# A change to a kernel

A Trainium2 kernel in Tile for eight cores. Each change is traced through the code before it is run; then its result is given, and at the end why.

## The reference

~~~python
import jax, jax.numpy as jnp
from jax import lax
import numpy as np
D_MODEL = 2048
BATCH = 1
SEQ = 256
DEPTH = 1
HEAD_DIM = 128
N_HEADS_MOBA = D_MODEL // (2 * HEAD_DIM)
N_HEADS_FOX = D_MODEL // (2 * HEAD_DIM)
MOBA_WIDTH = N_HEADS_MOBA * HEAD_DIM
FOX_WIDTH = N_HEADS_FOX * HEAD_DIM
MOBA_BLOCK = 256
MOBA_TOPK = 3
MOBA_Q_CHUNK = 64
FOX_Q_BLOCK = 128
D_FF = 4 * D_MODEL
RMS_EPS = 1e-6
IN_WIDTHS = (MOBA_WIDTH, MOBA_WIDTH, MOBA_WIDTH,
             FOX_WIDTH, FOX_WIDTH, FOX_WIDTH,
             N_HEADS_FOX,
             D_MODEL, D_MODEL)
D_IN = sum(IN_WIDTHS)
kernel_name = "moba_fox_gated_hybrid_layer"
def rms_norm(x, g):
    xf = x.astype(jnp.float32)
    y = xf * lax.rsqrt(jnp.mean(xf * xf, axis=-1, keepdims=True) + RMS_EPS)
    return (y * g.astype(jnp.float32)).astype(x.dtype)
def split_heads(t, n_heads):
    b, s, _ = t.shape
    return t.reshape(b, s, n_heads, HEAD_DIM).transpose(0, 2, 1, 3)
def merge_heads(t):
    b, h, s, d = t.shape
    return t.transpose(0, 2, 1, 3).reshape(b, s, h * d)
def to_chunks(a, c):
    a = a.reshape(a.shape[:2] + (a.shape[2] // c, c) + a.shape[3:])
    return jnp.moveaxis(a, 2, 0)
def from_chunks(a):
    a = jnp.moveaxis(a, 0, 2)
    return a.reshape(a.shape[:2] + (a.shape[2] * a.shape[3],) + a.shape[4:])
def alibi_slopes(n_heads):
    return jnp.exp2(-8.0 * jnp.arange(1, n_heads + 1, dtype=jnp.float32) / n_heads)
def moba_attention(q, k, v):
    b, h, s, d = q.shape
    s_pad = -(-s // MOBA_BLOCK) * MOBA_BLOCK
    pad = ((0, 0), (0, 0), (0, s_pad - s), (0, 0))
    q, k, v = jnp.pad(q, pad), jnp.pad(k, pad), jnp.pad(v, pad)
    nb = s_pad // MOBA_BLOCK
    n_sel = min(MOBA_TOPK, nb)
    scale = HEAD_DIM ** -0.5
    slopes = alibi_slopes(h)[None, :, None]
    kb = k.reshape(b, h, nb, MOBA_BLOCK, d)
    vb = v.reshape(b, h, nb, MOBA_BLOCK, d)
    kmean = jnp.mean(kb.astype(jnp.float32), axis=3)
    gate = jnp.einsum('bhtd,bhnd->bhtn', q.astype(jnp.float32), kmean)
    q_blk = jnp.arange(s_pad) // MOBA_BLOCK
    past = jnp.arange(nb)[None, :] < q_blk[:, None]
    gate = jnp.where(past, gate, -jnp.inf)
    top_vals, sel = lax.top_k(gate, n_sel)
    valid = jnp.isfinite(top_vals)
    bi = jnp.arange(b)[:, None, None, None]
    hi = jnp.arange(h)[None, :, None, None]
    blk_off = jnp.arange(MOBA_BLOCK)
    def chunk(args):
        ci, qc, selc, validc = args
        q_pos = ci * MOBA_Q_CHUNK + jnp.arange(MOBA_Q_CHUNK)
        own = (ci * MOBA_Q_CHUNK) // MOBA_BLOCK
        k_own = lax.dynamic_index_in_dim(kb, own, axis=2, keepdims=False)
        v_own = lax.dynamic_index_in_dim(vb, own, axis=2, keepdims=False)
        dist_own = (q_pos[:, None] - (own * MOBA_BLOCK + blk_off)[None, :])
        s_own = jnp.einsum('bhcd,bhsd->bhcs', qc, k_own).astype(jnp.float32) * scale
        s_own = s_own - slopes[..., None] * jnp.abs(dist_own).astype(jnp.float32)
        s_own = jnp.where(dist_own >= 0, s_own, -jnp.inf)
        k_sel = kb[bi, hi, selc]
        v_sel = vb[bi, hi, selc]
        s_sel = jnp.einsum('bhcd,bhcjsd->bhcjs', qc, k_sel).astype(jnp.float32) * scale
        sel_pos = selc[..., None] * MOBA_BLOCK + blk_off
        dist_sel = jnp.abs(q_pos[None, None, :, None, None] - sel_pos).astype(jnp.float32)
        s_sel = s_sel - slopes[..., None, None] * dist_sel
        s_sel = jnp.where(validc[..., None], s_sel, -jnp.inf)
        c, j = selc.shape[2], selc.shape[3]
        scores = jnp.concatenate([s_sel.reshape(b, h, c, j * MOBA_BLOCK), s_own], axis=-1)
        p = jax.nn.softmax(scores, axis=-1).astype(v.dtype)
        p_sel = p[..., :j * MOBA_BLOCK].reshape(b, h, c, j, MOBA_BLOCK)
        p_own = p[..., j * MOBA_BLOCK:]
        return (jnp.einsum('bhcjs,bhcjsd->bhcd', p_sel, v_sel)
                + jnp.einsum('bhcs,bhsd->bhcd', p_own, v_own))
    nc = s_pad // MOBA_Q_CHUNK
    out = lax.map(chunk, (jnp.arange(nc), to_chunks(q, MOBA_Q_CHUNK),
                          to_chunks(sel, MOBA_Q_CHUNK), to_chunks(valid, MOBA_Q_CHUNK)))
    return from_chunks(out)[:, :, :s]
def forgetting_attention(q, k, v, f_logit, b_forget):
    b, h, s, d = q.shape
    scale = HEAD_DIM ** -0.5
    log_f = jax.nn.log_sigmoid(f_logit.astype(jnp.float32) + b_forget.astype(jnp.float32))
    c = jnp.cumsum(log_f, axis=1).transpose(0, 2, 1)
    key_pos = jnp.arange(s)
    def chunk(args):
        ci, qc, cq = args
        sc = jnp.einsum('bhcd,bhsd->bhcs', qc, k).astype(jnp.float32) * scale
        sc = sc + cq[..., None] - c[:, :, None, :]
        q_pos = ci * FOX_Q_BLOCK + jnp.arange(FOX_Q_BLOCK)
        sc = jnp.where(q_pos[:, None] >= key_pos[None, :], sc, -jnp.inf)
        p = jax.nn.softmax(sc, axis=-1).astype(v.dtype)
        return jnp.einsum('bhcs,bhsd->bhcd', p, v)
    nc = s // FOX_Q_BLOCK
    cq = c.reshape(b, h, nc, FOX_Q_BLOCK).transpose(2, 0, 1, 3)
    out = lax.map(chunk, (jnp.arange(nc), to_chunks(q, FOX_Q_BLOCK), cq))
    return from_chunks(out)
def setup_float32(seed: int = 0) -> dict:
    key = jax.random.key(0)
    ks = jax.random.split(key, 11)
    f32 = jnp.float32
    def normal(k, shape, scale):
        return jax.random.normal(k, shape, f32) * scale
    return {
        "x": normal(ks[0], (BATCH, SEQ, D_MODEL), 1.0),
        "norm_mix_g": 1.0 + normal(ks[1], (D_MODEL,), 0.02),
        "w_in": normal(ks[2], (D_MODEL, D_IN), D_MODEL ** -0.5),
        "b_forget": 2.0 + normal(ks[3], (N_HEADS_FOX,), 0.5),
        "w_proj_a": normal(ks[4], (MOBA_WIDTH, D_MODEL), MOBA_WIDTH ** -0.5),
        "w_proj_b": normal(ks[5], (FOX_WIDTH, D_MODEL), FOX_WIDTH ** -0.5),
        "w_out": normal(ks[6], (D_MODEL, D_MODEL), D_MODEL ** -0.5),
        "norm_mlp_g": 1.0 + normal(ks[7], (D_MODEL,), 0.02),
        "w_up": normal(ks[8], (D_MODEL, D_FF), D_MODEL ** -0.5),
        "w_down": normal(ks[9], (D_FF, D_MODEL), D_FF ** -0.5),
        "norm_final_g": 1.0 + normal(ks[10], (D_MODEL,), 0.02),
    }
def reference_float32(x, norm_mix_g, w_in, b_forget, w_proj_a, w_proj_b, w_out,
              norm_mlp_g, w_up, w_down, norm_final_g):
    split_idx = list(np.cumsum(IN_WIDTHS)[:-1])
    for _ in range(DEPTH):
        hn = rms_norm(x, norm_mix_g)
        z = hn @ w_in
        q_a, k_a, v_a, q_b, k_b, v_b, f_logit, g_a, g_b = jnp.split(z, split_idx, axis=-1)
        a = moba_attention(split_heads(q_a, N_HEADS_MOBA), split_heads(k_a, N_HEADS_MOBA),
                           split_heads(v_a, N_HEADS_MOBA))
        bfx = forgetting_attention(split_heads(q_b, N_HEADS_FOX), split_heads(k_b, N_HEADS_FOX),
                                   split_heads(v_b, N_HEADS_FOX), f_logit, b_forget)
        a = merge_heads(a) @ w_proj_a
        bfx = merge_heads(bfx) @ w_proj_b
        merged = jax.nn.sigmoid(g_a) * a + jax.nn.sigmoid(g_b) * bfx
        x = x + merged @ w_out
        hm = rms_norm(x, norm_mlp_g)
        x = x + jnp.square(jax.nn.relu(hm @ w_up)) @ w_down
    return rms_norm(x, norm_final_g)
_drawn_inputs = setup_float32
def setup_float32(seed=0):
    import zlib
    import numpy as np
    out = dict(_drawn_inputs(seed))
    spreads = {}
    factors = {'norm_mix_g': 5.752, 'norm_mlp_g': 3.209, 'norm_final_g': 2.87}
    for name, (base, spread) in spreads.items():
        noise = np.random.default_rng([zlib.crc32(name.encode()), seed]).standard_normal(out[name].shape)
        drawn = base * np.exp(spread * noise) if base else spread * noise
        out[name] = __import__('jax').numpy.asarray(drawn.astype(out[name].dtype))
    for name, factor in factors.items():
        out[name] = (out[name] * factor).astype(out[name].dtype)
    return out
def setup_inputs():
    return {k: jnp.asarray(v).astype(jnp.bfloat16) for k, v in setup_float32(0).items()}
def reference(**inputs):
    out = reference_float32(**{k: v.astype(jnp.float32) for k, v in inputs.items()})
    return jax.tree.map(lambda v: v.astype(jnp.bfloat16), out)
~~~

## The kernel

This version passes the check below. Parts that the changes do not touch are left out, as marked.

~~~python
import contextlib
import numpy as np
import ml_dtypes
from concourse import mybir, bass
BF = mybir.dt.bfloat16
F32 = mybir.dt.float32
F32R = mybir.dt.float32r
ALU = mybir.AluOpType
ACT = mybir.ActivationFunctionType
AX = mybir.AxisListType
D = 2048
KT = 16
EPS = 1e-6
# ... lines 14 to 16 left out
def input_shard_spec():
    return {
        "w_proj_a": (None, ALL),
        "w_proj_b": (None, ALL),
        "w_out": (None, ALL),
        "norm_mlp_g": (ALL,),
        "w_up": (None, ALL),
        "w_down": (ALL, None),
# ... lines 25 to 34 stand in the diff
            par[c, 0] = 2.0 ** -(2 * c + 1)
            par[c, 1] = 2.0 ** -(2 * c + 2)
# ... lines 37 to 50 stand in the diff
        tc.sbuf_pool(name="w", bufs=1) as wp,
        tc.sbuf_pool(name="act", bufs=1) as ap,
        tc.sbuf_pool(name="tmp", bufs=2) as tp,
        tc.psum_pool(name="ps", bufs=8) as pp,
        tc.manual_schedule(engines={mybir.EngineType.PE, mybir.EngineType.DVE, mybir.EngineType.Activation, mybir.EngineType.SP}),
    ):
        def bank(name):
            return pp.tile([128, 512], F32, name=name, tag="ps")
# ... lines 59 to 62 left out
        def mark(name, i):
            for inst in held.get(name, ()):
                wait_for(inst, i.ins.name, "exchange first")
        def load(dst, src, after=None, small=False):
            i = nc.sync.dma_start(out=dst, in_=src, allow_slow_non_contiguous=True)
            if small:
                return
            depth = 7 if len(queued) < 18 else 4
            if len(queued) >= depth:
                wait_for(i.ins, queued[-depth].name, "bounded load queue")
            if after:
                held.setdefault(after, []).append(i.ins)
# ... lines 75 to 89 stand in the diff
        xT = ap.tile([128, 8, 256], BF, name="xT")
        xm_src = ap.tile([128, 274], BF, name="xm_src")
        xm_all = ap.tile([128, 8, 274], BF, name="xm_all")
        wq = wp.tile([128, KT, 770], BF, name="wq", tag="wA")
        wg = wp.tile([128, KT, 2, 256], BF, name="wg", tag="wB")
        wpa = wp.tile([128, 8, 256], BF, name="wpa")
        wpb = wp.tile([128, 8, 256], BF, name="wpb")
        wo = wp.tile([128, KT, 256], BF, name="wo")
        wu = wp.tile([128, KT, 1024], BF, name="wu")
        ident = early[:, 0:128]
        tri = early[:, 128:256]
        mask = early[:, 256:384]
        P = nc.gpsimd
        P.memset(ones[:], 1.0)
        P.affine_select(ident, ones[:], pattern=[[-1, 128]], compare_op=ALU.is_equal, fill=0.0, base=0, channel_multiplier=1)
        P.affine_select(tri, ones[:], pattern=[[1, 128]], compare_op=ALU.is_ge, fill=0.0, base=0, channel_multiplier=-1)
        for t in (g_my, g_mlp, prow):
            P.memset(t[:], 0.0)
# ... lines 108 to 117 stand in the diff
        V.memset(warm[:], 1.0)
        epsb = ap.tile([128, 1], F32, name="epsb")
        V.memset(epsb[:], EPS)
        pid_dve = nc.vector.partition_id()
        w3 = w_in[:, :].rearrange("(k p) n -> p k n", p=128)
        xv = x[0, :, :].rearrange("(h p) d -> p h d", p=128)
        def load_x(c, halves=(0, 1)):
            hs = slice(halves[0], halves[-1] + 1)
            load(x_sb[:, hs, c * 512:(c + 1) * 512], xv[:, hs, c * 512:(c + 1) * 512], small=len(halves) == 1)
        def load_w(c, js, after=None):
            ks = slice(4 * c, 4 * c + 4)
            for j in js:
                load(wq[:, ks, j * 256:(j + 1) * 256], w3[:, ks, bass.ds(qoff + j * 1024, 256)], after)
        load_x(0)
        load(gst[0:16, :], ins["norm_mix_g"][:].rearrange("(k p) -> k p", p=128), small=True)
        load_x(1, (0,))
        qoff_act = pid_act * 256 + (pid_act // 4) * 2048
        for j in range(3):
            nc.scalar.dma_start(out=wq[:, 0:4, j * 256:(j + 1) * 256], in_=w3[:, 0:4, bass.ds(qoff_act + j * 1024, 256)])
            if j == 0:
                nc.scalar.dma_start(out=x_my[:], in_=x[0, bass.ds(pid_act // 4 * 128, 128), bass.ds(pid_act % 4 * 256 + 1024, 256)])
        pid_sp = nc.sync.partition_id()
        qoff = pid_sp * 256 + (pid_sp // 4) * 2048
        load(g_my[0:2, :], ins["norm_mix_g"][bass.ds(pid_sp % 4 * 256 + 1024, 256)].rearrange("(k p) -> k p", p=128), small=True)
        load_x(1, (1,))
        load(xm_src[:, 258:274].rearrange("p (k n) -> p k n", n=8),
             w_in[bass.ds(pid_sp * 256, 256), 6144:6152].rearrange("(k p) n -> p k n", p=128), small=True)
# ... lines 145 to 149 left out
        load(prow[0:1, 2:6], par_d[bass.ds(pid_sp, 1), :], small=True)
        load(prow[0:1, 0:2], ins["b_forget"][bass.ds((pid_sp % 4) * 2, 2)].unsqueeze(0), small=True)
        load(g_mlp[0:2, :], ins["norm_mlp_g"][:].rearrange("(k p) -> k p", p=128), small=True)
        load_w(3, (1, 2, 0))
        for j in range(2):
            for c in range(4):
                ks = slice(c * 4, c * 4 + 4)
                load(wg[:, ks, j, :], w3[:, ks, bass.ds(pid_sp * 256 + 6152 + j * 2048, 256)])
        for wt, nm in ((wpa, "w_proj_a"), (wpb, "w_proj_b")):
            for c in range(2):
                ks = slice(c * 4, c * 4 + 4)
                load(wt[:, ks, :], ins[nm][:, :].rearrange("(k p) n -> p k n", p=128)[:, ks, :])
        load(x_own[:], xv[:, :, bass.ds(pid_sp * 256, 256)])
        for c in range(4):
            ks = slice(c * 4, c * 4 + 4)
            load(wo[:, ks, :], ins["w_out"][:, :].rearrange("(k p) n -> p k n", p=128)[:, ks, :],
                 after={1: "o_src0", 3: "o_src1"}.get(c))
        wu3 = ins["w_up"][:, :].rearrange("(r a p) n -> p a r n", a=2, p=128)
        wu4 = wu[:].rearrange("p (r a) n -> p a r n", a=2)
        for c in range(16):
            a, rs, fs = c % 4 // 2, slice(c % 2 * 4, c % 2 * 4 + 4), slice(c // 4 * 256, c // 4 * 256 + 256)
            load(wu4[:, a, rs, fs], wu3[:, a, rs, fs], after={0: "m_src0", 2: "m_src1", 3: "x2_src0", 4: "x2_src1"}.get(c))
        wd3 = ins["w_down"][:, :].rearrange("(k p) n -> p k n", p=128)
        wdA = wp.tile([128, 6, D], BF, name="wdA", tag="wA")
        wdB = wp.tile([128, 2, D], BF, name="wdB", tag="wB")
        wd = [wdA[:, f, :] for f in range(6)] + [wdB[:, f, :] for f in range(2)]
        for n in range(4):
            ns = slice(n * 512, n * 512 + 512)
# ... lines 178 to 203 stand in the diff
            sem_i = [0]
            def gather(dst, src):
                s = cc.sems[sem_i[0]]
# ... lines 207 to 216 stand in the diff
                T.matmul(wps[:, 0:256], lhsT=warm[:, 0:128], rhs=warm[:], start=True, stop=True)
            gT = ap.tile([128, 16], F32, name="gT")
            def gain_cols():
                gps = bank("gps")
                gpsb = gps[:].bitcast(BF)
                T.transpose(gpsb[:, 0:16], gst[0:16, :], early[0:16, 0:16])
                V.tensor_copy(gT[:], gpsb[:, 0:16])
            xm4 = xm_all[:].rearrange("p (h r) f -> p r h f", h=2)
# ... lines 225 to 229 left out
            q_ps, k_ps = bank("q_ps"), bank("k_ps")
            v_ps = [bank("v_ps0"), bank("v_ps1")]
            ss = ap.tile([128, 2, 2], F32, name="ss")
            def x_tiles(kk0):
                tps = bank("tps")
                tpsb = tps[:].bitcast(BF).rearrange("p (k t) -> p k t", t=256)
                for k in range(2):
                    for h in range(2):
                        T.transpose(tpsb[:, k, h * 128:(h + 1) * 128], x_sb[:, h, (kk0 + k) * 128:(kk0 + k + 1) * 128], ident)
                if kk0 == 0:
                    gain_cols()
                for k in range(2):
# ... lines 242 to 244 left out
                    else:
                        S.activation(xT[:, kk, :], tpsb[:, k, :], ACT.Copy, scale=gT[:, kk:kk + 1])
            def x_squares(c):
                for h in range(2):
                    sq = tp.tile([128, 512], BF, name="sq")
                    S.activation(sq[:], x_sb[:, h, c * 512:(c + 1) * 512], ACT.Square, accum_out=ss[:, h, c:c + 1])
# ... lines 251 to 254 left out
            def q_mm(kk, j):
                ps = (q_ps, k_ps)[j]
                for t in range(2):
                    o = j * 256 + t * 128
                    T.matmul(ps[:, t * 256:(t + 1) * 256].rearrange("p (h n) -> p h n", h=2), lhsT=wq[:, kk, o:o + 128], rhs=xt(kk),
                             start=kk == 0 and t == 0, stop=kk == KT - 1, skip_group_check=True)
            def v_mm(kk):
                w = 256 if kk < 4 else 258
                for h in range(2):
                    T.matmul(v_ps[h][:, 0:w], lhsT=xt(kk)[:, h, :], rhs=wq[:, kk, 512:512 + w],
                             start=kk == 0, stop=kk == KT - 1, skip_group_check=True)
            def f_mm(kk):
                for h in range(2):
                    T.matmul(v_ps[h][:, 256:258], lhsT=xt(kk)[:, h, :], rhs=wq[:, kk, 768:770],
                             start=False, stop=False, skip_group_check=True)
# ... lines 270 to 283 left out
            for j in range(2):
                for kk in range(4):
                    q_mm(kk, j)
                if j == 0:
                    mps = bank("mps")
                    mpsb = mps[:].bitcast(BF)
                    for a in range(2):
                        T.transpose(mpsb[:, a * 128:(a + 1) * 128], x_my[:, a * 128:(a + 1) * 128], ident)
                    T.transpose(mpsb[:, 256:384], g_my[:], ident)
# ... lines 293 to 295 left out
                    sqm = tp.tile([128, 256], BF, name="sqm")
                    S.activation(sqm[:], x_my[:], ACT.Square, accum_out=ssm[:])
                    V.tensor_copy(xm_src[:, 256:257], ssm[:])
                    mark("xm_src", V.tensor_tensor(xm_src[:, 257:258], ssm[:], xm_src[:, 256:257], ALU.subtract))
                    gather(xm_all[:], xm_src[:])
# ... lines 301 to 307 left out
            V.tensor_reduce(sst[:], ss[:], axis=AX.X, op=ALU.add)
            wf = wq[:, :, 768:770]
            V.tensor_copy(wf.rearrange("p (r a) f -> p r a f", a=2),
                          xm_all[:, :, 258:274].rearrange("p r (a f) -> p r a f", f=8)[:, :, :, bass.ds(pid_dve % 4 * 2, 2)])
            V.tensor_reduce(ssr[:], xm_all[:, :, 256:258].rearrange("p (h r) a -> p h r a", h=2), axis=AX.XY, op=ALU.add)
            V.tensor_tensor(sst[:], sst[:], ssr[:], ALU.add)
            S.activation(rstd[:], sst[:], ACT.Ln, scale=1.0 / D, bias=epsb[:])
            S.activation(rstd[:], rstd[:], ACT.Exp, scale=-0.5)
# ... lines 316 to 322 left out
            hps = bank("hps")
            hpsb = hps[:].bitcast(BF)
            T.transpose(hpsb[:, 0:128], g_mlp[:], ident)
            pps = bank("pps")
            T.matmul(pps[:, 0:6], lhsT=ones[:], rhs=prow[:], start=True, stop=True)
            V.tensor_copy(gT2[:], hpsb[:, 0:2])
            V.tensor_copy(par[:], pps[:, 0:6])
            r_ps = bank("r_ps")
            for h in range(2):
                T.matmul(r_ps[:, h * 128:(h + 1) * 128], lhsT=rqr[:, h:h + 1].broadcast_to([128, 128]), rhs=identr[:],
# ... lines 333 to 342 left out
            def gate_steps():
                for j, h in ((0, 0), (1, 0), (0, 1), (1, 1)):
                    ps = bank("g_ps")
                    g_ps[j, h] = ps
# ... lines 347 to 352 left out
            def fill(n):
# ... lines 354 to 371 left out
            for h in range(2):
                V.scalar_tensor_tensor(z[:, h, :], v_ps[h][:, 256:258], rstd[:, h:h + 1], par[:, 0:2], ALU.mult, ALU.add)
            S.activation(za[:], z[:], ACT.Abs)
            S.activation(za[:], za[:], ACT.Exp, scale=-1.0)
            S.activation(za[:], za[:], ACT.Ln, bias=1.0)
            V.scalar_tensor_tensor(lt[:], z[:], 0.0, za[:], ALU.min, ALU.subtract)
            V.scalar_tensor_tensor(lf[:], lt[:], par[:, 4:5], slope, ALU.mult, ALU.add)
            for h in range(2):
                S.activation(qT[:, :, h, :], q4[:, :, h, :], ACT.Copy)
            s_ps = [bank("s_ps0"), bank("s_ps1")]
# ... lines 382 to 384 left out
            def bcast(t, h, hd):
                return t[:, h, hd:hd + 1].broadcast_to([128, 128])
            c_ps = bank("c_ps")
            c4 = c_ps[:].rearrange("p (b h j) -> p b h j", b=2, h=2)
            mask2 = mask.unsqueeze(1).broadcast_to([128, 2, 128])
            nb0 = ap.tile([128, 2, 128], F32, name="nb0")
            nb1 = ap.tile([128, 2, 256], F32, name="nb1")
            def decays():
                for b in range(2):
                    for hd in range(2):
                        T.matmul(c4[:, b, hd, :], lhsT=bcast(lf, b, hd), rhs=tri, start=True, stop=True)
            def bias0():
                V.tensor_tensor(nb0[:], c4[:, 0, :, :], mask2, ALU.add)
                S.activation(nb1[:, :, 0:128], c4[:, 0, :, :], ACT.Copy)
            def bias1():
                for hd in range(2):
                    V.scalar_tensor_tensor(nb1[:, hd, 128:256], c4[:, 1, hd, :], nb1[:, hd, 127:128], mask, ALU.add, ALU.add)
            def scores(h):
                n = 128 * (h + 1)
                for hd in range(2):
                    T.matmul(s3[h][:, hd, 0:n], lhsT=qT[:, hd, h, :], rhs=kT[:, hd, 0:h + 1, :].rearrange("p a b -> p (a b)"),
                             start=True, stop=True)
            def softmax(h):
                n = 128 * (h + 1)
                lg = tp.tile([128, 2, 256], F32, name="lg")
                mx = tp.tile([128, 2], F32, name="mx")
                sm = tp.tile([128, 2], F32, name="sm")
                V.scalar_tensor_tensor(lg[:, :, 0:n], s3[h][:, :, 0:n], rq[:, h:h + 1], (nb0, nb1)[h][:], ALU.mult, ALU.add)
                V.tensor_reduce(mx[:], lg[:, :, 0:n], axis=AX.X, op=ALU.max, negate=True)
                for hd in range(2):
                    S.activation(pr[h][:, hd, 0:n], lg[:, hd, 0:n], ACT.Exp, bias=mx[:, hd:hd + 1], accum_out=sm[:, hd:hd + 1])
                return sm
            def normalize(h, sm):
                n = 128 * (h + 1)
                V.reciprocal(sm[:], sm[:])
                for hd in range(2):
                    V.tensor_scalar(pr[h][:, hd, 0:n], pr[h][:, hd, 0:n], sm[:, hd:hd + 1], 0.5, ALU.mult, ALU.mult)
            t_ps = {}
            def transp(h):
                t_ps[h] = bank("t_ps")
                tb = t_ps[h][:].bitcast(BF).rearrange("p (h j q) -> p h j q", h=2, q=128)
                for hd in range(2):
                    for j in range(h + 1):
                        T.transpose(tb[:, hd, j, :], pr[h][:, hd, j * 128:(j + 1) * 128], ident)
                if h == 0:
                    S.activation(pT[h][:, :, 0:1, :], tb[:, :, 0:1, :], ACT.Copy)
                else:
                    V.tensor_copy(pT[h][:], tb[:, :, 0:2, :])
            def pv(h):
                o_ps = bank("o_ps")
                for hd in range(2):
                    for j in range(h + 1):
                        T.matmul(o_ps[:, hd * 128:(hd + 1) * 128], lhsT=vt[:, j, hd * 128:(hd + 1) * 128], rhs=pT[h][:, hd, j, :],
                                 start=j == 0, stop=j == h)
                mark(f"o_src{h}", V.tensor_copy(o_src[h][:], o_ps[:, 0:256]))
                gather(o_all[h][:], o_src[h][:])
            def proj(h):
                p_ps = [[bank(f"p_ps{ab}{t}") for t in range(2)] for ab in range(2)]
                o4 = o_all[h][:].rearrange("p r (a b) -> p (r a) b", b=128)
                tt = [tp.tile([128, 256], F32, name=f"tt{ab}") for ab in range(2)]
                for t in range(2):
                    cs = slice(t * 128, (t + 1) * 128)
                    for ab in range(2):
                        wsb = wpa if ab == 0 else wpb
                        ps = p_ps[ab][t][:, 0:128]
                        for kk in range(8):
                            T.matmul(ps, lhsT=wsb[:, kk, cs], rhs=o4[:, ab * 8 + kk, :], start=kk == 0, stop=kk == 7)
                        V.scalar_tensor_tensor(tt[ab][:, cs], tg[h][ab][:, cs], 1.0, ps, ALU.add, ALU.mult)
                    last = V.tensor_tensor(m_src[h][:, cs], tt[0][:, cs], tt[1][:, cs], ALU.add)
                    if h == 1:
                        gather(m_half[t][:], m_src[h][:, cs])
                mark(f"m_src{h}", last)
                if h == 0:
                    gather(m_all[:], m_src[h][:])
            fill(10)
            decays()
            bias0()
            fill(9)
            scores(0)
            for h in range(2):
                S.activation(vt[:, h, :], v_ps[h][:, 0:256], ACT.Copy, scale=rstd[:, h:h + 1])
            sm0 = softmax(0)
            bias1()
            fill(8)
            scores(1)
            fill(27)
# ... lines 471 to 473 left out
            fill(10)
            pv(0)
            normalize(1, sm1)
            fill(30)
            transp(1)
            gate_out(0, 0)
            fill(11)
            pv(1)
            gate_out(1, 0)
            fill(2)
            proj(0)
            gate_out(0, 1)
            fill(32)
# ... lines 487 to 490 left out
            for h in range(2):
                m4 = m_all[:].rearrange("p r (a b) -> p r a b", b=128)
                w_ps = [bank("w_ps0"), bank("w_ps1")]
                for t in range(2):
                    wps = w_ps[t][:, 0:128]
                    T.matmul(wps, lhsT=x_own[:, h, t * 128:(t + 1) * 128], rhs=ident, start=True, stop=False)
                    for i in range(KT):
                        a, r = i // 8, i % 8
                        T.matmul(wps, lhsT=wo[:, 2 * r + a, t * 128:(t + 1) * 128],
                                 rhs=m4[:, r, a, :] if h == 0 else m_half[a][:, r, :], start=False, stop=i == KT - 1)
                    if t == 0:
                        S.activation(x2_src[h][:, 0:128], wps, ACT.Copy, scale=gT2[:, 0:1])
                    else:
                        mark(f"x2_src{h}", V.tensor_scalar_mul(x2_src[h][:, 128:256], wps, gT2[:, 1:2]))
# ... lines 505 to 525 stand in the diff
                if k0 == 0:
                    h_ps[fq, h] = bank("h_ps")
                ps = h_ps[fq, h]
                for i in range(k0, k1):
                    a, r = i // 8, i % 8
                    for f in range(2):
                        ff = fq * 2 + f
                        T.matmul(ps[:, f * 128:(f + 1) * 128], lhsT=wu[:, 2 * r + a, ff * 128:(ff + 1) * 128],
                                 rhs=x2_half[h][a][:, r, :],
                                 start=i == 0 and f == 0, stop=i == KT - 1, skip_group_check=True)
                if k1 == KT:
                    hr = tp.tile([128, 256], BF, name="hr")
                    S.activation(hr[:], ps[:, 0:256], ACT.Relu)
                    V.tensor_tensor(u[h][:, fq * 2:fq * 2 + 2, :].rearrange("p a b -> p (a b)"), hr[:], hr[:], ALU.mult)
            up(0, 0)
            first.close()
            cc = second.enter_context(tc.collective(replica_groups=groups, shared_outs=[t[:] for t in shared2], sems=11))
            sem_i[0] = 0
            up(0, 1)
            own_rows(0)
            own_rows(1)
            for fq in range(1, 4):
# ... lines 548 to 683 stand in the diff
~~~

## The check

Each version is built for the chip and then run in the instruction-level simulator with its race detector on. The run must end, and the outputs must be finite and agree with the reference within bounds. A version can fail by a data race, a semaphore race, a deadlock, NaN or inf, wrong values, a read of memory that it has not written, or a refusal by the build. The simulator fills memory that was never written with NaN and refuses most reads of bytes that still belong to an earlier tile. Tile gives a tile its slot at its first write; tiles of one tag take their slots in the order in which the code first writes them, while other ready work may be reordered; a deadlock over slots is found when the kernel is built.

## Change 1, to the kernel above

~~~diff
--- before.py
+++ after.py
@@ -25,10 +25,7 @@
     }
 def _consts():
     bf = ml_dtypes.bfloat16
-    p = np.arange(128)
-    base = np.zeros((128, 136), np.float32)
-    base[p, 7 + (p % 16) * 8] = 1.0
-    late = base.astype(bf)
+    pick = np.eye(8).astype(bf)
     par = np.zeros((8, 4), np.float32)
     for c in range(8):
         if c < 4:
@@ -37,14 +34,14 @@
         else:
             par[c, 2] = -1.0
             par[c, 3] = -1.0
-    return late, par.astype(bf)
+    return pick, par.astype(bf)
 def kernel(tc, ins, outs):
     nc = tc.nc
     x = ins["x"]
     w_in = ins["w_in"]
     out = outs[0]
-    late_np, par_np = _consts()
-    late_d = nc.inline_tensor(late_np, name="c_late")
+    pick_np, par_np = _consts()
+    pick_d = nc.inline_tensor(pick_np, name="c_pick")
     par_d = nc.inline_tensor(par_np, name="c_par")
     V, S, T = nc.vector, nc.scalar, nc.tensor
     with (
@@ -75,15 +72,15 @@
             queued.append(i.ins)
         early = ap.tile([128, 384], BF, name="early")
         ones = ap.tile([128, 128], BF, name="ones")
-        grpf = ap.tile([128, 128], F32R, name="grpf")
         identr = ap.tile([128, 128], F32R, name="identr")
-        late = ap.tile([128, 136], BF, name="late")
+        pick = ap.tile([128, 8], BF, name="pick")
         par = ap.tile([128, 6], F32, name="par")
         prow = ap.tile([128, 6], BF, name="prow")
         gst = ap.tile([128, 128], BF, name="gst")
         g_my = ap.tile([128, 128], BF, name="g_my")
         g_mlp = ap.tile([128, 128], BF, name="g_mlp")
         g3 = ap.tile([128, 256], BF, name="g3")
+        g3d = ap.tile([128, 8, 16], BF, name="g3d")
         x_sb = ap.tile([128, 2, D // 2], BF, name="x_sb")
         x_my = ap.tile([128, 256], BF, name="x_my")
         x_own = ap.tile([128, 2, 256], BF, name="x_own")
@@ -108,10 +105,6 @@
         P.memset(mask, 0.0)
         P.affine_select(mask, mask, pattern=[[-1, 128]], compare_op=ALU.is_ge, fill=NEG, base=0, channel_multiplier=1)
         P.affine_select(identr[:], ones[:], pattern=[[-1, 128]], compare_op=ALU.is_equal, fill=0.0, base=0, channel_multiplier=1)
-        g4 = grpf[:].rearrange("p (a b) -> p a b", b=8)
-        P.affine_select(g4, ones[:].rearrange("p (a b) -> p a b", b=8), pattern=[[-8, 16], [0, 8]], compare_op=ALU.is_ge, fill=0.0,
-                        base=0, channel_multiplier=1)
-        P.affine_select(g4, g4, pattern=[[8, 16], [0, 8]], compare_op=ALU.is_ge, fill=0.0, base=7, channel_multiplier=-1)
         nc.scalar.preload_act_table_set("natural_log_exp_and_others")
         pid_act = nc.scalar.partition_id()
         warm = ap.tile([128, 256], BF, name="warm")
@@ -178,26 +171,31 @@
             for c in range(0, 6, 2):
                 load(wdA[:, c:c + 2, ns], wd3[:, c:c + 2, ns])
             load(wdB[:, :, ns], wd3[:, 6:8, ns])
-        load(late[:], late_d[:, :], small=True)
-        load(g3[:], ins["norm_final_g"][:].rearrange("(j c) -> j c", c=256).unsqueeze(0).broadcast_to([16, 8, 256]), small=True)
+        load(pick[:], pick_d[bass.ds(pid_sp, 1), :].broadcast_to([128, 8]), small=True)
+        load(g3[:], ins["norm_final_g"][bass.ds(pid_sp * 256, 256)].unsqueeze(0).broadcast_to([128, 256]), small=True)
+        load(g3d[:], ins["norm_final_g"][:].rearrange("(j c) -> j c", c=256)[:, 240:256].unsqueeze(0).broadcast_to([128, 8, 16]), small=True)
         groups = [list(range(8))]
         o_src = [ap.tile([128, 256], BF, name=f"o_src{h}") for h in range(2)]
-        o_all = [ap.tile([128, 8, 256], BF, name=f"o_all{h}") for h in range(2)]
+        o_all = [ap.tile([128, 8, 256], BF, name=f"o_all{h}", tag=f"fo{h}") for h in range(2)]
         m_src = [ap.tile([128, 256], BF, name=f"m_src{h}") for h in range(2)]
         m_all = ap.tile([128, 8, 256], BF, name="m_all")
         m_half = [ap.tile([128, 8, 128], BF, name=f"m_half{t}") for t in range(2)]
         x2_src = [ap.tile([128, 256], BF, name=f"x2_src{h}") for h in range(2)]
         x2_half = [[ap.tile([128, 8, 128], BF, name=f"x2_half{h}{t}") for t in range(2)] for h in range(2)]
         xr_src = [ap.tile([128, 256], BF, name=f"xr_src{h}") for h in range(2)]
-        xr_own = [ap.tile([128, 256], BF, name=f"xr_own{h}") for h in range(2)]
-        rs_src0 = ap.tile([128, D], BF, name="rsh_src")
+        st = ap.tile([128, 2], F32, name="st")
+        st_all = ap.tile([128, 8, 2], F32, name="st_all")
+        rs_src0 = ap.tile([128, 8, 256], BF, name="rsh_src")
         rs_own0 = ap.tile([128, 8, 256], BF, name="rsh_own")
-        rs_src = [ap.tile([128, 512], BF, name=f"rs_src{n}") for n in range(4)]
-        rs_own = [ap.tile([128, 512], BF, name=f"rs_own{n}") for n in range(4)]
-        f_src = [ap.tile([128, 256], BF, name=f"f_src{h}") for h in range(2)]
-        f_all = [ap.tile([128, 8, 256], BF, name=f"f_all{h}") for h in range(2)]
+        widths = (128, 64, 48)
+        rs_src = [ap.tile([128, 8, w], BF, name=f"rs_src{n}") for n, w in enumerate(widths)]
+        rs_own = [ap.tile([128, 8, w], BF, name=f"rs_own{n}") for n, w in enumerate(widths)]
+        dr_src = [ap.tile([128, 64], BF, name=f"dr_src{n}") for n in range(2)]
+        dr_all = [ap.tile([128, 8, 64], BF, name=f"dr_all{n}") for n in range(2)]
+        f_src = [ap.tile([128, w], BF, name=f"f_src{h}") for h, w in enumerate((260, 244))]
+        f_all = [ap.tile([128, 8, w], BF, name=f"f_all{h}") for h, w in enumerate((260, 244))]
         shared1 = [xm_all] + o_all + [m_all] + m_half + x2_half[0] + x2_half[1]
-        shared2 = xr_own + [rs_own0] + rs_own + f_all
+        shared2 = [st_all, rs_own0] + rs_own + dr_all + f_all
         with contextlib.ExitStack() as second:
             first = contextlib.ExitStack()
             cc = first.enter_context(tc.collective(replica_groups=groups, shared_outs=[t[:] for t in shared1], sems=10))
@@ -207,10 +205,10 @@
                 sem_i[0] += 1
                 inc = cc.remote_dma_broadcast_einops(dst, src, remote_sem=s, repeat="R p f -> S p R f")
                 cc.wait_inc(s, inc, acquire=[dst])
-            def a2a(dst, src, pattern="R (S t) f -> S (R t) f"):
+            def a2a(dst, src):
                 s = cc.sems[sem_i[0]]
                 sem_i[0] += 1
-                inc = cc.remote_dma_broadcast_einops(dst, src, remote_sem=s, rearrange=pattern)
+                inc = cc.remote_dma_broadcast_einops(dst, src, remote_sem=s, rearrange="R p S f -> S p R f")
                 cc.wait_inc(s, inc, acquire=[dst])
             wps = bank("wps")
             for _ in range(10):
@@ -505,21 +503,14 @@
                     gather(x2_half[h][t][:], x2_src[h][:, t * 128:(t + 1) * 128])
                 S.activation(x2r[h][:, 0, :], w_ps[0][:, 0:128], ACT.Copy)
                 V.tensor_copy(x2r[h][:, 1, :], w_ps[1][:, 0:128])
-            xr_sem, xr_inc = [], []
             def own_rows(h):
                 xt_ps = bank("xt_ps")
                 xtb = xt_ps[:].bitcast(BF)
                 for t in range(2):
                     T.transpose(xtb[:, t * 128:(t + 1) * 128], x2r[h][:, t, :], ident)
                 V.tensor_copy(xr_src[h][:], xtb[:, 0:256])
-            def own_send(h):
-                if h == 0:
-                    xr_sem.append(cc.sems[sem_i[0]])
-                    sem_i[0] += 1
-                xr_inc.append(cc.remote_dma_broadcast_einops(xr_own[h][:], xr_src[h][:], remote_sem=xr_sem[0],
-                                                             rearrange="R (S t) f -> S (t R) f"))
-                if h == 1:
-                    cc.wait_inc(xr_sem[0], sum(xr_inc), acquire=[t[:] for t in xr_own])
+                sq = tp.tile([128, 256], BF, name="sq3")
+                S.activation(sq[:], xr_src[h][:], ACT.Square, accum_out=st[:, h:h + 1])
             u = [ap.tile([128, 8, 128], BF, name=f"u{h}") for h in range(2)]
             h_ps = {}
             def up(fq, h, k0=0, k1=KT):
@@ -548,136 +539,131 @@
                 for h in range(2):
                     up(fq, h)
                 if fq == 1:
-                    own_send(0)
-                    own_send(1)
+                    gather(st_all[:], st[:])
             xq = [ap.tile([128, 256], (F32, BF)[h], name=f"xq{h}") for h in range(2)]
+            xqd = ap.tile([128, 8, 16], BF, name="xqd")
             eq = ap.tile([128, 2], F32, name="eq")
-            y_ps = bank("y_ps")
-            def own_stats():
-                sr = tp.tile([128, 2], F32, name="sr")
-                for h in range(2):
-                    sq = tp.tile([128, 256], BF, name="sq3")
-                    S.activation(sq[:], xr_own[h][:], ACT.Square, accum_out=sr[:, h:h + 1])
-                return sr
-            def own_scale(sr):
-                rr_ps = bank("rr_ps")
-                T.matmul(rr_ps[:, 0:2], lhsT=grpf[:], rhs=sr[:].bitcast(F32R), start=True, stop=True)
+            def own_scale():
+                qs = tp.tile([128, 2], F32, name="qs")
                 q = tp.tile([128, 2], F32, name="q")
-                V.tensor_scalar(q[:], rr_ps[:, 0:2], 1.0 / D, EPS, ALU.mult, ALU.add)
+                V.tensor_reduce(qs[:], st_all[:].rearrange("p r h -> p h r"), axis=AX.X, op=ALU.add)
+                V.tensor_scalar(q[:], qs[:], 1.0 / D, EPS, ALU.mult, ALU.add)
                 V.scalar_tensor_tensor(eq[:], q[:], EPS, q[:], ALU.mult, ALU.mult)
                 for h in range(2):
-                    V.tensor_scalar_mul(xq[h][:], xr_own[h][:], q[:, h:h + 1])
-            shared_sem, shared_inc = [], []
-            started = {}
+                    V.tensor_scalar_mul(xq[h][:], xr_src[h][:], q[:, h:h + 1])
+            def own_direct():
+                V.tensor_tensor(xqd[:], xq[1][:, 240:256].unsqueeze(1).broadcast_to([128, 8, 16]),
+                                pick[:].unsqueeze(2).broadcast_to([128, 8, 16]), ALU.mult)
+            wd4 = [w.rearrange("p (j c) -> p j c", c=256) for w in wd]
+            started = []
             def start_down():
                 d_ps = bank("d_ps")
                 for ff in range(2):
-                    T.matmul(d_ps[:], lhsT=u[1][:, ff, :], rhs=wd[ff][:, 0:512], start=ff == 0, stop=False)
-                started[1, 0] = d_ps
-            def down(h, n, mid=None):
-                if h == 1 and n == 3:
-                    for lo, w in ((0, 256), (256, 128), (384, 128)):
-                        d_ps = bank("d_ps")
-                        o = n * 512 + lo
-                        for ff in range(8):
-                            T.matmul(d_ps[:, 0:w], lhsT=u[h][:, ff, :], rhs=wd[ff][:, o:o + w], start=ff == 0, stop=ff == 7)
-                        cs = slice(lo, lo + w)
-                        if lo < 384:
-                            S.activation(rs_src[n][:, cs], d_ps[:, 0:w], ACT.Copy)
-                        else:
-                            mark("rs_last", V.tensor_copy(rs_src[n][:, cs], d_ps[:, 0:w]))
-                        if lo != 256:
-                            cs = slice(256 if lo else 0, 512 if lo else 256)
-                            a2a(rs_own[n][:, cs], rs_src[n][:, cs])
-                    return
-                d_ps = started.pop((h, n), None) or bank("d_ps")
-                for ff in range(2 if (h, n) == (1, 0) else 0, 8):
-                    T.matmul(d_ps[:], lhsT=u[h][:, ff, :], rhs=wd[ff][:, n * 512:(n + 1) * 512], start=ff == 0, stop=ff == 7)
-                    if mid and ff == (5 if h == 0 else 7):
+                    T.matmul(d_ps[:], lhsT=u[1][:, ff, :], rhs=wd4[ff][:, :, 0:64], start=ff == 0, stop=False)
+                started.append(d_ps)
+            def down0(n, mid=None):
+                d_ps = bank("d_ps")
+                for ff in range(8):
+                    T.matmul(d_ps[:], lhsT=u[0][:, ff, :], rhs=wd[ff][:, n * 512:(n + 1) * 512], start=ff == 0, stop=ff == 7)
+                    if mid and ff == 5:
                         mid()
-                dst = rs_src[n][:] if h else rs_src0[:, n * 512:(n + 1) * 512]
-                if n % 2 or (h, n) == (1, 0):
+                dst = rs_src0[:, 2 * n:2 * n + 2, :].rearrange("p j c -> p (j c)")
+                if n % 2:
                     S.activation(dst, d_ps[:], ACT.Copy)
                 else:
                     V.tensor_copy(dst, d_ps[:])
-                if h == 1:
-                    if n == 0:
-                        shared_inc.clear()
-                        shared_sem.clear()
-                        shared_sem.append(cc.sems[sem_i[0]])
-                        sem_i[0] += 1
-                    shared_inc.append(cc.remote_dma_broadcast_einops(rs_own[n][:], rs_src[n][:], remote_sem=shared_sem[0],
-                                                                     rearrange="R (S t) f -> S (R t) f"))
-                    if n == 1:
-                        cc.wait_inc(shared_sem[0], sum(shared_inc), acquire=[rs_own[i][:] for i in (0, 1)])
-                    if n == 2:
-                        cc.wait_inc(shared_sem[0], sum(shared_inc), acquire=[rs_own[2][:], f_all[0][0:96]])
-                        nc.sync.dma_start(out=ov0[0:96], in_=f_all[0][0:96])
-                elif n == 3:
-                    a2a(rs_own0[:], rs_src0[:].rearrange("p (j f) -> p j f", j=8), "R (S t) j f -> S (t j) R f")
-            def reduce_rows(n):
-                for i in range(2):
-                    j = n * 2 + i
-                    T.matmul(y_ps[:, 0:256], lhsT=late[:, 7 - j:135 - j], rhs=rs_own[n][:, i * 256:(i + 1) * 256],
-                             start=j == 0, stop=j == 7)
-                if n == 1:
-                    T.matmul(y_ps[:, 0:256], lhsT=ident, rhs=xq[1][:], start=False, stop=False)
-            def sum_rows():
-                a4 = ap.tile([128, 4, 256], BF, name="a4")
-                a2 = ap.tile([128, 2, 256], BF, name="a2")
-                y0 = ap.tile([128, 256], F32, name="y0")
-                V.tensor_tensor(a4[:], rs_own0[:, 0:4, :], rs_own0[:, 4:8, :], ALU.add)
+                if n == 3:
+                    a2a(rs_own0[:], rs_src0[:])
+            def down1(c0, c1, j0=0, j1=8):
+                nj, w = j1 - j0, c1 - c0
+                d_ps = started.pop() if c0 == 0 else bank("d_ps")
+                ps = d_ps[:, 0:nj * w]
+                for ff in range(2 if c0 == 0 else 0, 8):
+                    T.matmul(ps, lhsT=u[1][:, ff, :], rhs=wd4[ff][:, j0:j1, c0:c1], start=ff == 0, stop=ff == 7)
+                return ps
+            def evac(n, o, w, ps):
+                S.activation(rs_src[n][:, :, o:o + w], ps.rearrange("p (j c) -> p j c", c=w), ACT.Copy)
+            def direct(i):
+                ps = down1(240, 256, 4 * i, 4 * i + 4)
+                V.tensor_tensor(dr_src[i][:], ps, xqd[:, 4 * i:4 * i + 4, :].rearrange("p j c -> p (j c)"), ALU.add)
+                gather(dr_all[i][:], dr_src[i][:])
+            def tree(h, own, cs, fs, zi):
+                w = own.shape[2]
+                a4 = tp.tile([128, 4, w], BF, name="a4")
+                a2 = tp.tile([128, 2, w], BF, name="a2")
+                y = tp.tile([128, w], F32, name="y0")
+                V.tensor_tensor(a4[:], own[:, 0:4, :], own[:, 4:8, :], ALU.add)
                 V.tensor_tensor(a2[:], a4[:, 0:2, :], a4[:, 2:4, :], ALU.add)
-                V.tensor_tensor(y0[:], a2[:, 0, :], xq[0][:], ALU.add)
-                V.tensor_tensor(y0[:], y0[:], a2[:, 1, :], ALU.add)
-                return y0[:]
-            def final_a(y):
-                sq = tp.tile([128, 256], BF, name="sq4")
-                ss_ = tp.tile([128, 1], F32, name="ss4")
-                S.activation(sq[:], y, ACT.Square, accum_out=ss_[:])
-                xg = tp.tile([128, 256], BF, name="xg")
-                V.tensor_tensor(xg[:], y, g3[:], ALU.mult)
-                return xg, ss_
-            def final_b(h, xg, ss_):
-                z_ps = bank("z_ps")
-                T.matmul(z_ps[:, 0:1], lhsT=grpf[:], rhs=ss_[:].bitcast(F32R), start=True, stop=True)
+                V.tensor_tensor(y[:], a2[:, 0, :], xq[h][:, cs], ALU.add)
+                V.tensor_tensor(y[:], y[:], a2[:, 1, :], ALU.add)
+                pack(h, y[:], cs, fs, zi)
+            def pack(h, y, cs, fs, zi):
+                sq = tp.tile([128, 128], BF, name="sq4")
+                S.activation(sq[:, 0:cs.stop - cs.start], y, ACT.Square, accum_out=f_src[h][:].bitcast(F32)[:, zi:zi + 1])
+                V.tensor_tensor(f_src[h][:, fs], y, g3[:, cs], ALU.mult)
+            def sum_senders(ps, own):
+                for r in range(8):
+                    T.matmul(ps, lhsT=ident, rhs=own[:, r, :], start=r == 0, stop=r == 7)
+            def inv_rms(z, bias):
                 r3 = tp.tile([128, 1], F32, name="r3")
-                S.activation(r3[:], z_ps[:, 0:1], ACT.Ln, scale=1.0 / D, bias=eq[:, h:h + 1])
+                S.activation(r3[:], z, ACT.Ln, scale=1.0 / D, bias=bias)
                 S.activation(r3[:], r3[:], ACT.Exp, scale=-0.5)
-                V.tensor_scalar_mul(f_src[h][:], xg[:], r3[:])
-                ov = out[0, h * 128:(h + 1) * 128, :].rearrange("(r t) (j c) -> (t j) r c", t=16, j=8)
-                if h == 0:
-                    f_send()
-                    return
-                for i in range(4):
-                    ps = slice(i * 32, (i + 1) * 32)
-                    gather(f_all[h][ps], f_src[h][ps])
-                for i in range(4):
-                    ps = slice(i * 32, (i + 1) * 32)
-                    (nc.sync if i % 2 == 0 else nc.scalar).dma_start(out=ov[ps], in_=f_all[h][ps])
-            ov0 = out[0, 0:128, :].rearrange("(r t) (j c) -> (t j) r c", t=16, j=8)
-            def f_send():
-                shared_inc.clear()
-                shared_sem.clear()
-                shared_sem.append(cc.sems[sem_i[0]])
-                sem_i[0] += 1
-                for i in range(3):
-                    ps = slice(i * 32, (i + 1) * 32)
-                    shared_inc.append(cc.remote_dma_broadcast_einops(f_all[0][ps], f_src[0][ps], remote_sem=shared_sem[0],
-                                                                     repeat="R p f -> S p R f"))
-            sr = own_stats()
-            down(0, 0)
-            own_scale(sr)
-            down(0, 1)
-            down(0, 2)
-            down(0, 3, mid=start_down)
-            down(1, 0)
-            down(1, 1)
-            fa0 = final_a(sum_rows())
-            down(1, 2, mid=lambda: final_b(0, *fa0))
-            down(1, 3)
-            gather(f_all[0][96:128], f_src[0][96:128])
-            nc.sync.dma_start(out=ov0[96:128], in_=f_all[0][96:128])
+                return r3
+            ov = [out[0, h * 128:(h + 1) * 128, :].rearrange("p (j c) -> p j c", c=256) for h in range(2)]
             for n in range(4):
-                reduce_rows(n)
-            final_b(1, *final_a(y_ps[:, 0:256]))
+                down0(n, mid=start_down if n == 3 else None)
+                if n == 0:
+                    own_scale()
+            evac(0, 0, 64, down1(0, 64))
+            evac(0, 64, 64, down1(64, 128))
+            a2a(rs_own[0][:], rs_src[0][:])
+            own_direct()
+            tree(0, rs_own0[:, :, 0:128], slice(0, 128), slice(0, 128), 128)
+            gather(f_all[0][:, :, 0:128], f_src[0][:, 0:128])
+            tree(0, rs_own0[:, :, 128:256], slice(128, 256), slice(128, 256), 129)
+            gather(f_all[0][:, :, 128:260], f_src[0][:, 128:260])
+            evac(1, 0, 64, down1(128, 192))
+            a2a(rs_own[1][:], rs_src[1][:])
+            tree(1, rs_own[0][:], slice(0, 128), slice(0, 128), 64)
+            gather(f_all[1][:, :, 0:130], f_src[1][:, 0:130])
+            evac(2, 0, 32, down1(192, 224))
+            evac(2, 32, 16, down1(224, 240))
+            a2a(rs_own[2][:], rs_src[2][:])
+            direct(0)
+            direct(1)
+            fo = [ap.tile([128, 8, 256], BF, name=f"fo{h}", tag=f"fo{h}") for h in range(2)]
+            zs = tp.tile([128, 1], F32, name="zs")
+            V.tensor_reduce(zs[:], f_all[0][:].bitcast(F32)[:, :, 128:130], axis=AX.XY, op=ALU.add)
+            r3 = inv_rms(zs[:], eq[:, 0:1])
+            V.tensor_scalar_mul(fo[0][:], f_all[0][:, :, 0:256], r3[:])
+            nc.sync.dma_start(out=ov[0], in_=fo[0][:])
+            y_ps = bank("y_ps")
+            T.matmul(y_ps[:, 0:112], lhsT=ident, rhs=xq[1][:, 128:240], start=True, stop=False)
+            for n, o, w in ((1, 0, 64), (2, 64, 48)):
+                for r in range(8):
+                    T.matmul(y_ps[:, o:o + w], lhsT=ident, rhs=rs_own[n][:, r, :], start=False, stop=r == 7, skip_group_check=True)
+            pack(1, y_ps[:, 0:112], slice(128, 240), slice(130, 242), 121)
+            gather(f_all[1][:, :, 130:244], f_src[1][:, 130:244])
+            yd = [bank("yd0"), bank("yd1")]
+            sd = tp.tile([128, 2], F32, name="sd")
+            for i in range(2):
+                sum_senders(yd[i][:, 0:64], dr_all[i])
+                sq = tp.tile([128, 64], BF, name="sq5")
+                S.activation(sq[:], yd[i][:, 0:64], ACT.Square, accum_out=sd[:, i:i + 1])
+            z3 = tp.tile([128, 3], F32, name="z3")
+            V.tensor_reduce(z3[:, 0:1], f_all[1][:].bitcast(F32)[:, :, 64:65], axis=AX.XY, op=ALU.add)
+            V.tensor_reduce(z3[:, 1:2], sd[:], axis=AX.X, op=ALU.add)
+            V.tensor_reduce(z3[:, 2:3], f_all[1][:].bitcast(F32)[:, :, 121:122], axis=AX.XY, op=ALU.add)
+            zt = tp.tile([128, 1], F32, name="zt")
+            V.tensor_reduce(zt[:], z3[:], axis=AX.X, op=ALU.add)
+            r3 = inv_rms(zt[:], eq[:, 1:2])
+            for i in range(2):
+                js = slice(4 * i, 4 * i + 4)
+                V.scalar_tensor_tensor(fo[1][:, js, 240:256], yd[i][:, 0:64].rearrange("p (j c) -> p j c", c=16), r3[:], g3d[:, js, :],
+                                       ALU.mult, ALU.mult)
+                V.tensor_scalar_mul(fo[1][:, js, 128:240], f_all[1][:, js, 130:242], r3[:])
+                if i == 0:
+                    V.tensor_scalar_mul(fo[1][:, js, 0:128], f_all[1][:, js, 0:128], r3[:])
+                else:
+                    S.activation(fo[1][:, js, 0:128], f_all[1][:, js, 0:128], ACT.Copy, scale=r3[:])
+                (nc.sync, nc.scalar)[i].dma_start(out=ov[1][:, js, :], in_=fo[1][:, js, :])
~~~

### Trace

1. Hunks in order.
   - `_consts`: `late` becomes `pick` (8x8 identity, bf16).
   - Setup: `grpf` and `late` removed; `pick`, `g3d` added; the two Pool selects for `grpf` go.
   - Loads: `pick` row by `pid_sp`; `g3` holds own 256 gains; `g3d` holds columns 240:256 of each block.
   - Tiles: `o_all` gains tag `fo{h}`; `xr_own` goes; `st`, `st_all`, `dr_*` are new; `rs_*` widths 128/64/48; `f_*` widths 260/244; `shared2` is rewritten.
   - `a2a`: pattern `R p S f -> S p R f`.
   - `own_rows`: adds a Square into `st`; `own_send` goes.
   - After `fq == 1`: `gather(st_all[:], st[:])`.
   - Tail: rewritten with `down0`, `down1`, `direct`, `tree`, `pack`, `fo`, `y_ps`, `yd`.

2. Removed names. Do any readers survive? `grpf` was read in `own_scale` and `final_b`, both replaced. `late` was read in `reduce_rows`, gone. `identr` keeps its own select and is still read by `r_ps`. `rs_last` appears in no printed `after=` map, so dropping its `mark` frees no printed load. Left-out lines cannot be checked.

3. Loads. `pick_d[bass.ds(pid_sp, 1), :]` is [1,8], broadcast to [128,8] on SP after `pid_sp` is set; a DMA source may repeat. `norm_final_g` is absent from the printed shard entries, and the old code viewed it as 8x256, so `pid_sp * 256` plus 256 ends at most at 2048. `g3d` takes 8 runs of 16 per partition. All have SBUF destinations with distinct elements.

4. Semaphores of the second collective, `sems=11`, index reset to 0. Uses: `st_all` 0, `rs_own0` 1, `rs_own[0]` 2, `f_all[0]` left 3, right 4, `rs_own[1]` 5, `f_all[1]` left 6, `rs_own[2]` 7, `direct(0)` 8, `direct(1)` 9, `f_all[1]` right 10. That is eleven, with the last index 10. Each transfer has its own semaphore and one `wait_inc`, so no increment can satisfy another transfer's wait. The old shared semaphores are gone. Every destination (`st_all`, `rs_own0`, `rs_own`, `dr_all`, `f_all`) is in `shared2`.

5. Ownership. Old rows were spread over cores; now core c keeps all 128 rows of half h and columns 256c..256c+255. `xr_src[h]` holds precisely that after the transposes. `rs_src0[:, 2n:2n+2, :]` receives columns 512n..512n+511: n=0 gives j 0,1; n=3 gives j 6,7. The exchange sends slab j to core j, stored by sender R; summing over R is right.

6. `st`. Activation writes `st[:, h]` for both halves before the gather. `st_all` is [128,8,2] F32; reducing `p h r` over X gives [128,2] full row squares. `q = mean + eps`, `eq = EPS*q*q`, `xq = x2*q`, as the unnormalised MLP requires. `own_scale` follows `down0(0)`, after the gather in code, and reads the acquired tile.

7. `down1` column runs. (0,64): 8*64=512, continuing the bank that `start_down` opened for ff 0,1; ff runs 2..7, stop at 7. (64,128), (128,192): 512 each. (192,224): 256. (224,240): 128. `direct`: 4*16=64 twice. The sum 64+64+64+32+16+16 is 256. `evac` offsets 0/64, 0, 0/32 fill widths 128, 64, 48 completely before their sends. Could the matmul between `start_down` and its continuation clear the open bank? `down0(3)` uses another live tile, hence another bank; the Trainium skill (PSUM) says a first matmul clears bits only in its own bank and quadrants. Closed.

8. The rhs `wd4[ff][:, :, 0:64]` is three-dimensional while `d_ps[:]` is flat at 512. Is that refused? Counts agree at 512, the moving limit, in the same (j c) order. The printed lines include no matmul with exactly this pairing; they show nothing against it either. It stays a residual builder question.

9. `f_src` packing by bytes. Half 0: 260 bf16 = 520 bytes; data 0:256 ends at byte 512; F32 slots 128, 129 are bytes 512..519. Half 1: data 0:128; slot 64 is bytes 256..259, bf16 128:130; data 130:242; slot 121 is bytes 484..487, bf16 242:244. No overlap, all aligned. Sends 0:128/128:260 and 0:130/130:244 each follow the packs that write those bytes. The later pack on half 1 writes bytes outside the earlier send's source.

10. `direct`. `xqd` is `xq[1][:, 240:256]` times `pick`, nonzero only at j = own core. Each sender's `dr_src` is its partial product plus its own residual; the eight-way sum in `yd` carries every residual once. `sd` thus holds complete squares of 64 columns per i. `z3` adds slot 64, both `sd`, and slot 121 over all r: all 2048 columns, none twice.

11. `y_ps`. The first matmul starts 0:112, setting those bits after clearing the bank; the sixteen adds on 0:64 and 64:112 use `start=False`, so they accumulate. Does the open group matter? The first line lacks `skip_group_check`, the later ones have it; each range ends with `stop` at r=7. `pack` reads from Activation and Vector: Tile serializes two engines on one bank of a tensor. Each Vector instruction has one PSUM input.

12. Slots. `fo[h]` is [128,8,256] bf16, equal to `o_all[h]`. The last reads of `o_all` are `proj` matmuls, long before. Could a peer still write it? Each gather into it had its wait before `proj` read, and each destination is written once. All of `fo[1]`: 240:256, 128:240, 0:128 for js 0:4 and 4:8, before each half's store. Closed.

13. Space per partition, padded to 32 bytes. Removed: about 24,976 (`rs_*` 16,384 with `f_all` 8,192 among them offset partly by what follows). Correcting that grouping: `rs_src`+`rs_own` 8 tiles were 8,192 together, `f_all` 8,192, `f_src` 1,024, `xr_own` 1,024, `a4/a2/y0` 4,096, others about 2,450. Added: about 24,400, including doubled `a4/a2/y0` at 4,096. No growth.

14. Order. Engines run in code order: Vector waits in `tree(0)` for `rs_own0`, sent by every core after `down0(3)`, whose copies precede it. `tree(1)` waits on `rs_own[0]`, sent before. `direct` frees its banks after that. Live banks are few: two `direct` banks, `y_ps`, two `yd`. No core withholds a send that precedes its wait, so no cycle forms.

15. Weighing. No certain fault was met. The riskiest new access is the packed `f_src`/`f_all` F32 view, closed by slots 128, 129, 64 and 121 falling in their gaps; reuse of `o_all` as `fo` is closed by the earlier `proj` reads. Left over are the builder's handling of the three-dimensional moving operand and the mixed group flags. The forecast is a pass.

Verdict before the run: it passes the check (chance of passing: 71 in 100).

### Result

The version produced NaN or inf.

~~~text
concourse.bass_interp.WorkerFailure: Worker process crashed during simulation: 1 (exit code 1), 3 (exit code 1), 5 (exit code 1), 7 (exit code 1)
Worker 1 raised bass_rust.NonfiniteError: f_src0_260 has 1 nan elements, 0.005918560606060606%
(The other workers' errors are in this exception's `raised`, and on stderr.)
~~~

## Trying a fix

The message finds one NaN in `f_src0_260`, the half 0 source. Its percentage is 1/16896, and 16896 is 128 * 132: exactly the bfloat16 send `f_src[0][:, 128:260]`. `pack` writes finite F32 sums of squares into F32 slots 128 and 129, but the new `gather` reads each as two bfloat16 elements. The low half of an F32 holds arbitrary mantissa bits, and one of the 256 such halves has all exponent bits set, which is a bfloat16 NaN. `f_src[1]` has the same slip at slots 64 and 121. Here the transfers can read the sums as F32. In that view a pair of bfloat16 values takes its exponent from the upper, finite value, so it is finite too. Declaring both tile lists F32, as `st` and `st_all` already are, makes source, destination and `shared_outs` agree; data is then accessed through bfloat16 views.

~~~diff
--- before.py
+++ after.py
@@ -193,6 +193,6 @@
         dr_src = [ap.tile([128, 64], BF, name=f"dr_src{n}") for n in range(2)]
         dr_all = [ap.tile([128, 8, 64], BF, name=f"dr_all{n}") for n in range(2)]
-        f_src = [ap.tile([128, w], BF, name=f"f_src{h}") for h, w in enumerate((260, 244))]
-        f_all = [ap.tile([128, 8, w], BF, name=f"f_all{h}") for h, w in enumerate((260, 244))]
+        f_src = [ap.tile([128, w], F32, name=f"f_src{h}") for h, w in enumerate((130, 122))]
+        f_all = [ap.tile([128, 8, w], F32, name=f"f_all{h}") for h, w in enumerate((130, 122))]
         shared1 = [xm_all] + o_all + [m_all] + m_half + x2_half[0] + x2_half[1]
         shared2 = [st_all, rs_own0] + rs_own + dr_all + f_all
@@ -600,6 +600,6 @@
             def pack(h, y, cs, fs, zi):
                 sq = tp.tile([128, 128], BF, name="sq4")
-                S.activation(sq[:, 0:cs.stop - cs.start], y, ACT.Square, accum_out=f_src[h][:].bitcast(F32)[:, zi:zi + 1])
-                V.tensor_tensor(f_src[h][:, fs], y, g3[:, cs], ALU.mult)
+                S.activation(sq[:, 0:cs.stop - cs.start], y, ACT.Square, accum_out=f_src[h][:, zi:zi + 1])
+                V.tensor_tensor(f_src[h][:].bitcast(BF)[:, fs], y, g3[:, cs], ALU.mult)
             def sum_senders(ps, own):
                 for r in range(8):
@@ -620,11 +620,11 @@
             own_direct()
             tree(0, rs_own0[:, :, 0:128], slice(0, 128), slice(0, 128), 128)
-            gather(f_all[0][:, :, 0:128], f_src[0][:, 0:128])
+            gather(f_all[0][:, :, 0:64], f_src[0][:, 0:64])
             tree(0, rs_own0[:, :, 128:256], slice(128, 256), slice(128, 256), 129)
-            gather(f_all[0][:, :, 128:260], f_src[0][:, 128:260])
+            gather(f_all[0][:, :, 64:130], f_src[0][:, 64:130])
             evac(1, 0, 64, down1(128, 192))
             a2a(rs_own[1][:], rs_src[1][:])
             tree(1, rs_own[0][:], slice(0, 128), slice(0, 128), 64)
-            gather(f_all[1][:, :, 0:130], f_src[1][:, 0:130])
+            gather(f_all[1][:, :, 0:65], f_src[1][:, 0:65])
             evac(2, 0, 32, down1(192, 224))
             evac(2, 32, 16, down1(224, 240))
@@ -634,7 +634,7 @@
             fo = [ap.tile([128, 8, 256], BF, name=f"fo{h}", tag=f"fo{h}") for h in range(2)]
             zs = tp.tile([128, 1], F32, name="zs")
-            V.tensor_reduce(zs[:], f_all[0][:].bitcast(F32)[:, :, 128:130], axis=AX.XY, op=ALU.add)
+            V.tensor_reduce(zs[:], f_all[0][:, :, 128:130], axis=AX.XY, op=ALU.add)
             r3 = inv_rms(zs[:], eq[:, 0:1])
-            V.tensor_scalar_mul(fo[0][:], f_all[0][:, :, 0:256], r3[:])
+            V.tensor_scalar_mul(fo[0][:], f_all[0][:].bitcast(BF)[:, :, 0:256], r3[:])
             nc.sync.dma_start(out=ov[0], in_=fo[0][:])
             y_ps = bank("y_ps")
@@ -644,5 +644,5 @@
                     T.matmul(y_ps[:, o:o + w], lhsT=ident, rhs=rs_own[n][:, r, :], start=False, stop=r == 7, skip_group_check=True)
             pack(1, y_ps[:, 0:112], slice(128, 240), slice(130, 242), 121)
-            gather(f_all[1][:, :, 130:244], f_src[1][:, 130:244])
+            gather(f_all[1][:, :, 65:122], f_src[1][:, 65:122])
             yd = [bank("yd0"), bank("yd1")]
             sd = tp.tile([128, 2], F32, name="sd")
@@ -652,7 +652,7 @@
                 S.activation(sq[:], yd[i][:, 0:64], ACT.Square, accum_out=sd[:, i:i + 1])
             z3 = tp.tile([128, 3], F32, name="z3")
-            V.tensor_reduce(z3[:, 0:1], f_all[1][:].bitcast(F32)[:, :, 64:65], axis=AX.XY, op=ALU.add)
+            V.tensor_reduce(z3[:, 0:1], f_all[1][:, :, 64:65], axis=AX.XY, op=ALU.add)
             V.tensor_reduce(z3[:, 1:2], sd[:], axis=AX.X, op=ALU.add)
-            V.tensor_reduce(z3[:, 2:3], f_all[1][:].bitcast(F32)[:, :, 121:122], axis=AX.XY, op=ALU.add)
+            V.tensor_reduce(z3[:, 2:3], f_all[1][:, :, 121:122], axis=AX.XY, op=ALU.add)
             zt = tp.tile([128, 1], F32, name="zt")
             V.tensor_reduce(zt[:], z3[:], axis=AX.X, op=ALU.add)
@@ -662,8 +662,8 @@
                 V.scalar_tensor_tensor(fo[1][:, js, 240:256], yd[i][:, 0:64].rearrange("p (j c) -> p j c", c=16), r3[:], g3d[:, js, :],
                                        ALU.mult, ALU.mult)
-                V.tensor_scalar_mul(fo[1][:, js, 128:240], f_all[1][:, js, 130:242], r3[:])
+                V.tensor_scalar_mul(fo[1][:, js, 128:240], f_all[1][:].bitcast(BF)[:, js, 130:242], r3[:])
                 if i == 0:
-                    V.tensor_scalar_mul(fo[1][:, js, 0:128], f_all[1][:, js, 0:128], r3[:])
+                    V.tensor_scalar_mul(fo[1][:, js, 0:128], f_all[1][:].bitcast(BF)[:, js, 0:128], r3[:])
                 else:
-                    S.activation(fo[1][:, js, 0:128], f_all[1][:, js, 0:128], ACT.Copy, scale=r3[:])
+                    S.activation(fo[1][:, js, 0:128], f_all[1][:].bitcast(BF)[:, js, 0:128], ACT.Copy, scale=r3[:])
                 (nc.sync, nc.scalar)[i].dma_start(out=ov[1][:, js, :], in_=fo[1][:, js, :])
~~~

Every transfer of a sum now reads it as the F32 it is, and paired bfloat16 data stays finite in that view. The F32 ranges 0:64, 64:130, 0:65 and 65:122 name the same bytes as before, so space, semaphores and destinations do not change. The new risk is a three-dimensional bitcast from F32 to bfloat16. Code after the failing send, chiefly the mixed group flags on `y_ps`, may still hide a fault. Passing remains more likely. Chance of passing: 80 in 100.

The patched version stopped with an error in the simulator.

~~~text
concourse.bass_interp.WorkerFailure: Worker process crashed during simulation: 1 (exit code 1), 2 (exit code 1), 3 (exit code 1), 4 (exit code 1), 5 (exit code 1), 6 (exit code 1), 7 (exit code 1), 8 (exit code 1)
Worker 1 raised RuntimeError: Attempt to read from psum tensor y_ps_1366 but that data is in the middle of an accumulation group.
(The other workers' errors are in this exception's `raised`, and on stderr.)
~~~

### A second try, on top of the first

The NaN is gone: the first fault is cured, and another that it hid now shows, after the F32 sends of half 1's first part. `pack` reads `y_ps[:, 0:112]` while its accumulation group counts as open. The opening matmul is checked and covers 0:112 with `start=True, stop=False`. Only the later matmuls on 0:64 and 64:112 carry `stop=r == 7`, and they all have `skip_group_check=True`, so no checked matmul closes the group. Change 1's opening matmul set this off. Each range needs its own checked group, opened and closed on the same columns. Splitting the residual matmul supplies that without skipping a check; as in `pv`, one range ends before the next starts. `sum_senders` and `down1` already pair their flags.

~~~diff
--- before.py
+++ after.py
@@ -639,8 +639,8 @@
             nc.sync.dma_start(out=ov[0], in_=fo[0][:])
             y_ps = bank("y_ps")
-            T.matmul(y_ps[:, 0:112], lhsT=ident, rhs=xq[1][:, 128:240], start=True, stop=False)
             for n, o, w in ((1, 0, 64), (2, 64, 48)):
+                T.matmul(y_ps[:, o:o + w], lhsT=ident, rhs=xq[1][:, 128 + o:128 + o + w], start=True, stop=False)
                 for r in range(8):
-                    T.matmul(y_ps[:, o:o + w], lhsT=ident, rhs=rs_own[n][:, r, :], start=False, stop=r == 7, skip_group_check=True)
+                    T.matmul(y_ps[:, o:o + w], lhsT=ident, rhs=rs_own[n][:, r, :], start=False, stop=r == 7)
             pack(1, y_ps[:, 0:112], slice(128, 240), slice(130, 242), 121)
             gather(f_all[1][:, :, 65:122], f_src[1][:, 65:122])
~~~

Each column range now opens with its residual and closes at `r == 7`, with the group check active. The second `start=True` clears written-bits of the bank but no data, and the first range needs no further addition, so `pack` reads two finished sums. The cost is one more matmul and no more space. The remaining risk is in code not yet reached: the `yd` sums, the last reductions, the stores and the final values. Chance of passing: 88 in 100.

The patched version passed the check.

The run confirms both causes: after the first patch the NaN is gone, and after the second the read of `y_ps` is accepted; the patched version was not run on a chip. Both patches satisfy the checks by honest declarations while the program moves the same bytes and forms the same sums. So both only quiet the check. For the second, the Trainium skill (PSUM) says that the flag on a group's last matmul has no observable effect, and the refused form opened the bank once and then only added to it. Neither patch skips a check, and no part of the change is given up. The half 1 declarations were not tested apart, and neither were the split and the dropping of `skip_group_check`. The second try's "Each range needs its own checked group" is stricter than the rule: `q_mm` skips the check in all its matmuls, starts two ranges of a bank with one `start`, and passes.

## Why change 1 failed

Two rules decide, read from the messages and borne out by the patches. The simulator tests a read's values in the dtype of the view that is read, and it refuses a read of PSUM columns whose checked accumulation group is still open. Before the change `f_src` held bfloat16 values alone and no sum of squares was sent in it, and `reduce_rows` opened and closed its group on one range, 0:256, with no check skipped.

On a chip this copy moves bytes without a cast, and the sums are read back as F32, so only the checker objects.

The trace in hindsight. Step 9 missed the first fault, though what it says of the bytes is true. It concluded "No overlap, all aligned" and never asked in which dtype each consumer reads them. The printed code shows the answer: the tile is declared `BF`, the sums are stored through `.bitcast(F32)`, and the sends have no bitcast. Step 15 even named this view the riskiest access, then closed it by placement alone.

Step 11 asked about the second fault and passed over it. It noted that the opening matmul is checked and the later ones are not, yet took `stop` at r=7 as the end of each range; the first try's run refused that form. Step 15 left the mixed flags as a doubt, and they were a fault. Step 8's three-dimensional operand was also doubted; the patched version leaves it alone and passes.

Step 13's total is muddled: its first parenthesis is wrong, though its corrected list does sum to about 24,980, and there is no growth of note.

To carry over. Where a change packs fp32 sums into a bf16 tile that a DMA then sends, check the dtype the send declares, not only the byte offsets: the low half of an fp32 word can read as a bf16 NaN or inf. Where a checked matmul opens an accumulation group, look for a checked one that closes it.
